# A change to a kernel

A Trainium2 kernel in raw Bass. Each change is traced through the code before it is run; then its result is given, and at the end why.

## The inputs

From the reference program:

~~~python
D_MODEL = 1024
BATCH = 1
SEQ = 1024
DEPTH = 1
DEC_BATCH = 1
DEC_SEQ = 512
PAST_LEN = 128
RWKV_HEAD = 64
RWKV_WIDTH = D_MODEL // 2
RWKV_HEADS = RWKV_WIDTH // RWKV_HEAD
DECAY_LORA = 64
ICLR_LORA = 64
GATE_LORA = 128
GN_EPS = 64e-5
MLA_HEADS = 8
QK_NOPE = 64
QK_ROPE = 32
V_HEAD = 64
Q_LORA = 768
KV_LORA = 256
ROPE_THETA = 10000.0
Q_BLOCK = 128
N_GROUPS = 4
EXPERTS_PER_GROUP = 8
N_EXPERTS = N_GROUPS * EXPERTS_PER_GROUP
TOP_K = 2
D_EXPERT = 256
MOE_BLOCK = 128
N_BRANCHES = 2
EPS = 1e-6
RWKV_COLS = 3 * RWKV_WIDTH + 2 * DECAY_LORA + 2 * ICLR_LORA + GATE_LORA
MLA_COLS = Q_LORA + KV_LORA + QK_ROPE
GATE_COLS = N_BRANCHES * D_MODEL
IN_COLS = RWKV_COLS + MLA_COLS + GATE_COLS
RWKV_SPLITS = (RWKV_WIDTH, 2 * RWKV_WIDTH, 3 * RWKV_WIDTH,
               3 * RWKV_WIDTH + DECAY_LORA, 3 * RWKV_WIDTH + 2 * DECAY_LORA,
               3 * RWKV_WIDTH + 2 * DECAY_LORA + ICLR_LORA,
               3 * RWKV_WIDTH + 2 * DECAY_LORA + 2 * ICLR_LORA)
~~~

The reference program's inputs, by name, type and shape:

~~~text
x_prompt: float32 [1, 1024, 1024]
x_sample: float32 [1, 512, 1024]
c_prompt: float32 [1, 1024]
c_sample: float32 [1, 1024]
w_ada: float32 [1, 1024, 6144]
b_ada: float32 [1, 6144]
norm1: float32 [1, 1024]
w_in: float32 [1, 1024, 5024]
shift_mu: float32 [1, 2, 1920]
decay_w0: float32 [1, 2, 512]
decay_up: float32 [1, 2, 64, 512]
iclr_a0: float32 [1, 2, 512]
iclr_up: float32 [1, 2, 64, 512]
gate_up: float32 [1, 128, 512]
k_k: float32 [1, 512]
k_a: float32 [1, 512]
r_k: float32 [1, 8, 64]
gn_w: float32 [1, 512]
gn_b: float32 [1, 512]
w_o_rwkv: float32 [1, 512, 1024]
q_a_norm: float32 [1, 768]
w_uq: float32 [1, 768, 768]
kv_a_norm: float32 [1, 256]
w_uk: float32 [1, 256, 512]
w_uv: float32 [1, 256, 512]
q_nope_norm: float32 [1, 64]
q_rope_norm: float32 [1, 32]
k_nope_norm: float32 [1, 64]
k_rope_norm: float32 [1, 32]
w_o_mla: float32 [1, 512, 1024]
b_merge: float32 [1, 2048]
w_out: float32 [1, 1024, 1024]
norm2: float32 [1, 1024]
w_rg: float32 [1, 1024, 4]
b_rg: float32 [1, 4]
w_re: float32 [1, 1024, 32]
b_re: float32 [1, 32]
w13: float32 [1, 32, 1024, 512]
w2: float32 [1, 32, 256, 1024]
~~~

## The kernel

This version passes the check below. Parts that the changes do not touch are left out, as marked.

~~~python
from contextlib import ExitStack
import numpy as np
import concourse.bass as bass
from concourse import mybir
ALU = mybir.AluOpType
ACT = mybir.ActivationFunctionType
AX = mybir.AxisListType
F32 = mybir.dt.float32
I32 = mybir.dt.int32
U32 = mybir.dt.uint32
F32R = mybir.dt.float32r
P = 128
D = 1024
DF = D // P
SEQS = (1024, 512)
TOK = sum(SEQS)
TT = TOK // P
NB = 512
NT = TOK // NB
# ... lines 20 to 28 left out
SHIFT1, SCALE1, GATE1, SHIFT2, SCALE2, GATE2 = range(6)
N_SHIFTED = 24
N_GATES = 16
class Chain:
    def __init__(self, eng, sem, base=0, i=None, per=0):
        self.eng, self.sem, self.base, self.i, self.per, self.n = eng, sem, base, i, per, 0
    def value(self):
        v = self.base + self.n
        return v if self.i is None else self.i * self.per + v
    def __call__(self, ins):
        self.n += 1
        ins.then_inc(self.sem, 1)
        self.eng.wait_ge(self.sem, self.value())
    def end(self):
        assert self.i is None or self.n == self.per, (self.n, self.per)
# ... lines 44 to 53 left out
    def sb(self, name, shape, dt=F32):
        return self.ctx.enter_context(self.nc.sbuf_tensor(name, shape, dt))
    def ps(self, name, shape, dt=F32):
        return self.ctx.enter_context(self.nc.psum_tensor(name, shape, dt))
    def sem(self, name):
        self.sems.append(self.nc.alloc_semaphore(name))
        return self.sems[-1]
def col(consts, name, k=0, n=None):
# ... lines 62 to 67 left out
def keep_busy(nc, consts, out, n):
    for _ in range(n):
        nc.tensor.matmul(out, consts["ident"][:], consts["p_end"][:].rearrange("p d f n -> p (d f n)"), start=True, stop=True)
# ... lines 71 to 92 left out
        pick = s.sb("mod_pick", [P, 2])
# ... lines 94 to 297 left out
def project_in_and_operands(nc, dram, consts, h_hi, h_lo):
# ... lines 299 to 301 left out
    with ExitStack() as ctx:
        s = Scope(nc, ctx)
        PAIRS = (N_SHIFTED + N_GATES) // 2
# ... lines 305 to 309 left out
        row = s.sb("p_row", [P, 2, TOK + 3])
# ... lines 311 to 322 left out
        WIDE = [P, RF, P]
# ... lines 324 to 326 left out
        e_in = [s.sb("e_in0", WIDE), th_w[1]]
        p_ex, p_inv = e_ex, e_in
        outs = s.sb("wkv_out", [P, 2, 2, RF, 4, CH])
        ps = s.ps("ps_in", [P, 2, NT, NB])
# ... lines 331 to 334 left out
        w_split = [s.sem(f"w_in_split{b}") for b in range(2)]
        w_loaded = [s.sem(f"w_in_loaded{b}") for b in range(2)]
        full = [[s.sem(f"in_full{b}{n}") for n in range(NT)] for b in range(2)]
        copied = [s.sem(f"in_copied{b}") for b in range(2)]
        mixed, mix_stored, ready, own = (s.sem("in_" + n) for n in ("mixed", "stored", "ready", "own"))
# ... lines 340 to 582 left out
        def _(dve):
# ... lines 584 to 608 left out
            def exponents(t, d):
                dve.wait_ge(m["thw_ready"], 2 * t + (d + 1))
                step(nc.vector.tensor_scalar(th_w[d][:], th_w[d][:], -0.5 * DECAY, -0.5 * DECAY, ALU.mult, ALU.add))
                flat = lambda x: x[:].rearrange("p f t -> p (f t)")
# ... lines 613 to 659 left out
HEADS = 8
BLK = 32
LEVELS = 5
def wkv_scan(nc, dram, consts):
    with ExitStack() as ctx:
# ... lines 665 to 672 left out
        blk = s.sb("block_selectors", [P, 4])
# ... lines 674 to 691 left out
        Q = s.ps("ps_wkv_q", [P, 2, 2, RF * CH])
        W = s.ps("ps_wkv_w", [P, H, CH])
        S = s.ps("ps_wkv_s", [P, 2, RF * CH])
        LV = s.ps("ps_wkv_levels", [P, 2, 2 * H, BLK])
        G = s.ps("ps_wkv_g", [P, 2, 512])
# ... lines 697 to 719 left out
        def decay(i, k, d, f):
            n, to = where(i + k, d), 1 - chunk(k, d)
# ... lines 722 to 1081 left out
        def _(dve):
# ... lines 1083 to 1090 left out
            def turned(dst, src):
                flat = lambda a: a.rearrange("p h t -> p (h t)")
# ... lines 1093 to 1180 left out
NOPE, ROPE = 64, 32
# ... lines 1182 to 1189 left out
def mla_project(nc, dram, consts):
    with ExitStack() as ctx:
# ... lines 1192 to 1298 left out
                mm = nc.tensor.matmul(ps_st[:, at:at + 1], lat_sum[:, t % 2, b], consts["ones"][:, 0:1], start=True, stop=True)
# ... lines 1300 to 1435 left out
        def _(pool):
            def rope_heads(t):
# ... lines 1438 to 1452 left out
                wide = [P, HEADS, ROPE]
# ... lines 1454 to 1568 left out
def attention(nc, dram, consts, om_t):
    with ExitStack() as ctx:
# ... lines 1571 to 1591 left out
        PAIRS = HEADS // 2
        K0, K1 = SEQS[0] // P, SEQS[1] // P
        rows = [(0, t, K0) for t in range(0, K0, QT)] + [(SEQS[0], K0 + t, K1) for t in range(0, K1, QT)]
        groups = [(pair,) + row for pair in range(PAIRS) for row in rows]
        of_group = lambda nk: [((j,), h) for j in range(QT) for h in range(2)] if nk == K0 else [(tuple(range(QT)), h) for h in range(2)]
        units = [(g,) + unit for g, group in enumerate(groups) for unit in of_group(group[3])]
        N, G = len(units), len(groups)
# ... lines 1599 to 1608 left out
        K, Q = 0, 1
        parts = [(0, h, kind, at) for h in range(2) for kind, at in ((K, half_0), (Q, half_0), (K, half_1))]
        split_at, needed = {}, {}
        for pair in range(PAIRS):
            own = [(1, 0, Q, half_1), (3, 1, Q, half_1), (5, 0, K, last), (7, 0, Q, last), (9, 1, K, last), (11, 1, Q, last)]
# ... lines 1614 to 1642 left out
        def _(pe):
            def scores(n):
# ... lines 1645 to 1650 left out
                for c in range(2):
                    row = P * (t + js[c % len(js)])
# ... lines 1653 to 1671 left out
            def values(g, i):
# ... lines 1673 to 1745 left out
        def _(dve):
# ... lines 1747 to 1768 left out
            def inverse(n):
# ... lines 1770 to 1778 left out
                    ins = nc.vector.tensor_scalar(inv_wide[:, g % 2, 2 * j + h], consts["ones"][:, 0:64], inv[:, n % 2, c:c + 1], None, ALU.mult)
# ... lines 1780 to 1799 left out
EXPERTS, GROUPS, PER_GROUP = 32, 4, 8
ROUTER = GROUPS + EXPERTS
def finish_and_merge(nc, dram, consts, om_t, merged):
    with ExitStack() as ctx:
# ... lines 1804 to 1807 left out
        GB, RB, PITCH = 4, 3, 4
# ... lines 1809 to 1814 left out
        gate = s.sb("branch_gate", [P, GB, NB])
# ... lines 1816 to 1821 left out
        ps = s.ps("ps_branch", [P, 2, NB])
# ... lines 1823 to 1828 left out
        g_in = [s.sem(f"fm_gate_in{b}") for b in range(GB)]
# ... lines 1830 to 1993 left out
        def _(dve):
# ... lines 1995 to 2060 left out
            for u in range(len(units)):
# ... lines 2062 to 2082 left out
                if u == half + 4:
# ... lines 2084 to 2092 stand in the diff
        w2 = consts["w2_tile"]
        w_now = w2[:].rearrange("p b k d -> p (b k) d")
        w_r = s.sb("w_router", [P, DF, ROUTER])
        b_r = s.sb("b_router", [P, ROUTER])
# ... lines 2097 to 2099 left out
        h2 = s.sb("h2_tile", [P, 2, D])
# ... lines 2101 to 2111 stand in the diff
        x1_stored = [s.sem(f"x1_stored{n}") for n in range(NT)]
# ... lines 2113 to 2157 left out
        def _(pool):
            pool.dma_start(norm2, dram["norm2"][:].partition_broadcast(P)).then_inc(m["norm_in"], 16)
            pool.wait_ge(consts["mod_stored"], 16 * TT)
            for q in range(2):
                for j, part in enumerate((GATE1, SHIFT2, SCALE2)):
                    row = (part * 2 + q) * DF
# ... lines 2164 to 2168 left out
        def _(pe):
            def part(t, n, k):
# ... lines 2171 to 2186 left out
            def turn(t):
# ... lines 2188 to 2192 left out
                mm.then_inc(m["t_full"], 1)
            def route(t):
                pe.wait_ge(m["t_copied"], t + 1)
                if t > 0:
                    pe.wait_ge(m["r_done"], t)
# ... lines 2198 to 2203 stand in the diff
            for t in range(2, TT):
                pe.wait_ge(m["staged"], t + 1)
                pe.wait_ge(m["x1_ready"], t - 1)
# ... lines 2207 to 2218 stand in the diff
                if t >= 2:
                    act.wait_ge(m["full"], t - 1)
                nc.scalar.copy(stage_hi[:, t % 2], tile(t)).then_inc(m["hi_ready"], 1)
            def copy_turned(t):
                act.wait_ge(m["t_full"], t + 1)
# ... lines 2224 to 2233 left out
            for t in range(TT):
# ... lines 2235 to 2244 left out
                nc.scalar.activation(st[:, b, 2:3], st[:, b, 1:2], ACT.Sqrt).then_inc(m["sqrt"], 1)
# ... lines 2246 to 2249 left out
        def _(dve):
# ... lines 2251 to 2259 stand in the diff
                dve.wait_ge(m["w_hi_ready"], k + 1)
                nc.vector.tensor_tensor(w_lo[:, k], w_now[:, k % 4], w_hi[:, k].bitcast(F32), ALU.subtract).then_inc(m["w_split"], 1)
            dve.wait_ge(m["norm_in"], 16)
            for q in range(2):
# ... lines 2264 to 2279 stand in the diff
                nc.vector.reciprocal(st[:, b, 2:3], st[:, b, 2:3]).then_inc(m["inverse"], 1)
                dve.wait_ge(m["inverse"], t + 1)
                if t == 0:
                    dve.wait_ge(m["gain2"], 2)
                nc.vector.scalar_tensor_tensor(out=by_chunk(h2[:, b]), in0=tile(t), scalar=st[:, b, 2:3], in1=by_chunk(rows[:, q, 2]),
                                               op0=ALU.mult, op1=ALU.mult).then_inc(m["h2_scaled"], 1)
                dve.wait_ge(m["h2_scaled"], t + 1)
# ... lines 2287 to 2298 stand in the diff
STATIC = OWN + 2
FAR = 1e30
TABLES = {}
_n = 0
for _name, _w in (("rank_groups", GROUPS), ("rank_experts", EXPERTS), ("full_at", TT - 1), ("expert_no", EXPERTS), ("over_no", OVER),
                  ("pick", TOP * TT), ("row_no", MB), ("block_no", BLOCKS), ("before", P)):
    TABLES[_name] = (_n, _w)
    _n += _w
NTABLES = _n
def route_and_experts(nc, dram, consts, merged, logits, weight):
    with ExitStack() as ctx:
        s = Scope(nc, ctx)
        G, E, T, F2, HK = GROUPS, EXPERTS, TT, D_EXPERT // P, DF // 2
        KT = TOP * T
        def table(name):
            first, width = TABLES[name]
            return consts["tables"][:, first:first + width]
        SLOTS = NT + 1
        raw = s.sb("w13_now", [P, DF, 2 * D_EXPERT])
        gates = s.sb("gate2_broadcast", [P, 2, D])
        row_gate = s.sb("row_gate", [P, 2, D])
        gate_part = consts["latents_then_v"]
        row_w = s.sb("row_weights", [P, BLOCKS, 2])
        row_w_now = s.sb("row_weights_now", [P, 2, 2])
        no_row = s.sb("no_row", [P, 1])
        w2 = consts["w2_tile"]
        xb = s.sb("xb", [P, 2, D])
        xt_hi, xt_lo = s.sb("xb_high", [P, 2, DF, P], F32R), s.sb("xb_low", [P, 2, DF, P], F32R)
        th = s.sb("gate_tanh", [P, D_EXPERT])
# ... lines 2328 to 2334 stand in the diff
        ps_h = [s.ps(f"ps_hidden{b}", [P, 2 * D_EXPERT]) for b in range(2)]
        ps_ht = s.ps("ps_hidden_t", [P, F2, P])
        ps_ids = s.ps("ps_ids", [P, 512])
        early = ExitStack()
        e = Scope(nc, early)
        first = e.sb("w13_first", [P, DF, 2 * D_EXPERT])
# ... lines 2341 to 2361 stand in the diff
        x_in, from_ready, to_ready, stored, weights_ready = (pair(n) for n in ("x_in", "from_ready", "to_ready", "stored", "weights_ready"))
# ... lines 2363 to 2384 left out
        def _(sp):
# ... lines 2386 to 2425 left out
                    load_w2(ts[b], b, e[b])
# ... lines 2427 to 2438 stand in the diff
                                        bounds_check=TOK - 1, oob_is_err=False).then_inc(x_in[b], 16)
# ... lines 2440 to 2451 left out
            for t in range(STATIC + 4):
# ... lines 2453 to 2459 stand in the diff
                    store(t - 4)
            def body(i, ts):
                for b in range(2):
                    pool.wait_ge(x_in[b], (OWN // 2) * 16 + 16 * i)
                    alone(pool, m["unread"])
                    nc.gpsimd.tensor_copy(from_now[:, b:b + 1], row_from[:, bass.ds(2 * i + (OWN + b), 1)]).then_inc(from_ready[b], 1)
# ... lines 2466 to 2475 left out
                for b in range(2):
                    pool.wait_ge(stored[0], (OWN // 2) * 16 + 16 * i + 16 * b)
                    alone(pool, m["unread"])
                    pool.wait_ge(stored[1], (OWN // 2) * 16 + 16 * i)
                    alone(pool, m["unread"])
                    nc.gpsimd.tensor_copy(to_now[:, b:b + 1], row_to[:, bass.ds(2 * i + (OWN + b), 1)]).then_inc(to_ready[b], 1)
# ... lines 2482 to 2484 left out
                    scatter(b, to_now[:, b:b + 1])
# ... lines 2486 to 2505 stand in the diff
                if not isinstance(t, int) or t >= 2:
                    pe.wait_ge(m["x_hi"], t - 1)
                    pe.wait_ge(m["x_lo"], t - 1)
# ... lines 2509 to 2512 left out
                for k in range(DF):
                    mm = nc.tensor.transpose(ps_xy[b][:, k // 4, P * (k % 4):P * (k % 4) + P], xb[:, b, P * k:P * k + P], consts["ident"][:])
                mm.then_inc(m["turned"], 1)
# ... lines 2516 to 2522 stand in the diff
                    if plain:
# ... lines 2524 to 2540 left out
            def out_of_hidden(t, b, x_turned):
# ... lines 2542 to 2544 left out
                pe.wait_ge(m["x_lo"], t + x_turned)
# ... lines 2546 to 2550 left out
            for t in range(STATIC):
# ... lines 2552 to 2557 stand in the diff
                turn_hidden(t)
            out_of_hidden(STATIC - 1, 1, 1)
# ... lines 2560 to 2566 left out
                    out_of_hidden(ts[b], b, 1)
# ... lines 2568 to 2576 stand in the diff
                if not isinstance(t, int) or t >= 2:
# ... lines 2578 to 2592 left out
            def gate(t, b):
                act.wait_ge(m["h_full"], t + 1)
                if not isinstance(t, int) or t >= 1:
                    act.wait_ge(m["hidden"], t)
                nc.scalar.activation(th[:], ps_h[b][:, 0:D_EXPERT], ACT.Tanh, scale=0.5).then_inc(m["tanh"], 1)
# ... lines 2598 to 2639 left out
            for b in range(2):
                act.wait_ge(stored[b], 8 * STATIC)
# ... lines 2642 to 2645 left out
        @block.vector
# ... lines 2647 to 2689 stand in the diff
            dve.wait_ge(m["ratio"], 1)
            do(V.tensor_scalar(part, ratio, 1.0, None, ALU.add))
            do(V.reciprocal(part, part))
# ... lines 2693 to 2705 stand in the diff
            do(V.tensor_tensor(away, ends, over, ALU.subtract))
            do(V.scalar_tensor_tensor(out=away, in0=away, scalar=float(OWN - 1), in1=table("expert_no"), op0=ALU.add, op1=ALU.subtract))
            do(V.tensor_tensor(prod, hot, each(away), ALU.mult))
            do(V.tensor_reduce(flat(shift), prod, AX.X, ALU.add))
            do(V.tensor_tensor(full_c, rank.unsqueeze(2).to_broadcast([P, KT, TT - 1]), table("full_at").unsqueeze(1).to_broadcast([P, KT, TT - 1]), ALU.is_ge))
            do(V.tensor_reduce(full, full_c, AX.X, ALU.add))
            do(V.scalar_tensor_tensor(out=row, in0=full, scalar=-float(MB), in1=rank, op0=ALU.mult, op1=ALU.add))
# ... lines 2713 to 2719 stand in the diff
                V.tensor_tensor(block_hot[:, c, 0], block_hot[:, c, 1], table("pick")[:, c].unsqueeze(2).to_broadcast([P, T, BLOCKS]), ALU.mult).then_inc(m["own"], 1)
                do.n += 1
                do(V.tensor_tensor(block_hot[:, c, 1], block_hot[:, c, 1], weight[:, k].unsqueeze(2).to_broadcast([P, T, BLOCKS]), ALU.mult))
# ... lines 2723 to 2748 stand in the diff
                    dve.sem_inc(m["x_lo"], 1)
                    return
                V.tensor_tensor(xt_lo[:, b].rearrange("p (a k) t -> p a (k t)", a=2), ps_xy[b][:],
                                xt_hi[:, b].bitcast(F32).rearrange("p (a k) t -> p a (k t)", a=2), ALU.subtract).then_inc(m["x_lo"], 1)
            def weights_low(t, b, h):
                dve.wait_ge(m["w_hi"], 2 * t - 2 * PLAIN + (h + 1))
                V.tensor_tensor(w_lo[b][:, ks(h)], w13_at[slot(t, b)][:, ks(h)], w_hi[b][:, ks(h)].bitcast(F32), ALU.subtract).then_inc(m["w_lo"], 1)
            def gate(t, b):
                dve.wait_ge(m["tanh"], t + 1)
                V.scalar_tensor_tensor(out=th[:], in0=th[:], scalar=1.0, in1=ps_h[b][:, 0:D_EXPERT], op0=ALU.add, op1=ALU.mult).then_inc(m["gated"], 1)
                dve.wait_ge(m["gated"], t + 1)
                if not isinstance(t, int) or t >= 1:
                    dve.wait_ge(m["ht_full"], t)
                V.scalar_tensor_tensor(out=hid[:], in0=th[:], scalar=0.5, in1=ps_h[b][:, D_EXPERT:2 * D_EXPERT], op0=ALU.mult,
                                       op1=ALU.mult).then_inc(m["hidden"], 1)
            def keep_output(t, b):
                dve.wait_ge(m["y_full"], t + 1)
                if not isinstance(t, int) or t >= 2:
# ... lines 2767 to 2780 stand in the diff
                    keep_output(t - 1, 1 - b)
            keep_output(STATIC - 1, 1)
# ... lines 2783 to 2793 left out
def encoder(nc, dram):
    with ExitStack() as ctx:
        s = Scope(nc, ctx)
        consts = {
            "cols": s.sb("cols", [P, NCOLS]),
            "ident": s.sb("ident", [P, P]),
            "ones": s.sb("ones", [P, P]),
            "mod": s.sb("mod", [P, 6, 2, DF]),
            "scale1": s.sb("scale1", [P, 2, DF]),
# ... lines 2803 to 2812 left out
        consts["latents_then_v"] = s.sb("latents_then_v", [P, 1024])
# ... lines 2814 to 2816 left out
        consts["w13_in"] = [[s.sem(f"moe_w13_in{n}{h}") for h in range(2)] for n in range(NT + 2)]
# ... lines 2818 to 2830 stand in the diff
        weight = s.sb("weight", [P, TOP, TT])
        route_and_experts(nc, dram, consts, merged, logits, weight)
INTERNAL = {
    "mod_rows": (96, P),
# ... lines 2835 to 2843 left out
def _tiles(w, width):
    K, M = w.shape
    return np.ascontiguousarray(w.reshape(K // P, P, M // width, width).transpose(2, 1, 0, 3))
def _lay_out(inputs):
    a = {k: np.asarray(v) for k, v in inputs.items()}
    one = {k: v[0] for k, v in a.items() if k not in ("x_prompt", "x_sample", "c_prompt", "c_sample")}
# ... lines 2850 to 2856 left out
    wide = np.zeros((D, P), w_in.dtype)
    wide[:, 64:96] = w_in[:, rw + q + kv:rw + q + kv + rope]
    out["w_in"] = _tiles(np.concatenate([w_in[:, :rw], wide, w_in[:, rw:rw + q + kv], w_in[:, rw + q + kv + rope:]], 1), P)
    def columns(v, width):
        v = v.reshape(-1)
        full = np.zeros((width, P), np.float32)
# ... lines 2863 to 2876 left out
def more_layouts(out, one):
# ... lines 2878 to 2889 left out
    tables = np.zeros((P, NTABLES), np.float32)
# ... lines 2891 to 2926 left out
    dram = {k: nc.dram_tensor(f"in_{k}", v.shape, mybir.dt.from_np(v.dtype), kind="ExternalInput").ap() for k, v in arrays.items()}
    for k, shape in INTERNAL.items():
        dram[k] = nc.dram_tensor(k, shape, INTERNAL_TYPES.get(k, F32), kind="Internal").ap()
# ... lines 2930 to 2934 left out
~~~

## The check

Each version is built for the chip and then run in the instruction-level simulator with its race detector on. The run must end, and the outputs must be finite and agree with the reference within bounds. A version can fail by a data race, a semaphore race, a deadlock, NaN or inf, wrong values, a read of memory that it has not written, or a refusal by the build. The simulator fills memory that was never written with NaN and refuses most reads of bytes that still belong to an earlier tile.

## Change 1, to the kernel above

~~~diff
--- before.py
+++ after.py
@@ -2084,9 +2084,24 @@
                     oa_low(1)
                 if u == half + 10:
                     oa_low(2)
+TOP = 2
+MB = P
+def routes_of(area):
+    at, out = 0, {}
+    for name, shape in (("hot", (TOP, TT, EXPERTS)), ("rank", (TOP, TT)), ("expert", (TOP, TT)), ("g_in", (TT, GROUPS)), ("ratio", (TT,)), ("counts", (EXPERTS,))):
+        n = int(np.prod(shape))
+        part = area[:, at:at + n]
+        if len(shape) == 3:
+            part = part.rearrange("p (k t e) -> p k t e", k=shape[0], t=shape[1])
+        elif len(shape) == 2:
+            part = part.rearrange("p (k t) -> p k t", k=shape[0])
+        out[name], at = part, at + n
+    return out
 def w13_slot(merged, n):
     return merged[:, :, NB * n:NB * n + NB]
 def output_and_router(nc, dram, consts, merged, logits):
+    G, E, T = GROUPS, EXPERTS, TT
+    own = consts["routes"]
     with ExitStack() as ctx:
         s = Scope(nc, ctx)
         w_hi, w_lo = s.sb("w_out_high", [P, DF, D], F32R), s.sb("w_out_low", [P, DF, D], F32R)
@@ -2101,11 +2116,22 @@
         h2_t = s.sb("h2_turned", [P, DF, P])
         st = s.sb("x1_stat", [P, 2, 3])
         norm2 = h2_t[:].rearrange("p k t -> p (k t)")
+        before, not_before = s.sb("before_high", [P, P], F32R), s.sb("not_before_high", [P, P], F32R)
+        hots = s.sb("tile_hots", [P, 2, E], F32R)
+        own_hot = s.sb("own_row_hot", [P, TOP, MB], F32R)
+        own_pick = s.sb("own_pick", [P, TOP, 2, E], F32R)
+        g_hot, g_far = s.sb("tile_group_hot", [P, G]), s.sb("tile_group_far", [P, G])
+        e_in, e_one = s.sb("tile_experts", [P, E]), s.sb("tile_expert_hot", [P, E])
+        best = s.sb("tile_best", [P, 5])
+        ranked_hot = s.sb("tile_ranked", [P, TOP, E])
+        own_place, own_vacant = s.sb("own_place", [P, E]), s.sb("own_vacant", [P, E])
         ps = [s.ps(f"ps_out{b}", [P, 2, 512]) for b in range(2)]
         ps_t = s.ps("ps_h2_t", [P, 2, 512])
         ps_r = s.ps("ps_router", [P, 512])
+        ps_own = s.ps("ps_own_rows", [P, 512])
+        own_ids, ranks = ps_own[:, 0:2 * E], ps_own[:, 256:256 + E]
         m = {n: s.sem("out_" + n) for n in ("router_in", "norm_in", "own", "gain2", "hi_ready", "staged", "full", "scaled", "x1_ready", "squared", "sqrt_in",
-                                            "sqrt", "inverse", "h2_scaled", "h2_ready", "t_full", "t_copied", "r_full", "r_done", "w_hi_ready", "w_split", "tables_in")}
+                                            "sqrt", "inverse", "h2_scaled", "h2_ready", "t_full", "t_copied", "r_full", "r_done", "w_hi_ready", "w_split", "tables_in", "before", "hots", "ranked", "own_hot", "own_full", "counted", "placed")}
         w_loaded = [s.sem(f"w_out_loaded{b}") for b in range(4)]
         x_loaded = [s.sem(f"out_x_loaded{b}") for b in range(2)]
         rows_loaded = [s.sem(f"out_rows{q}") for q in range(2)]
@@ -2198,6 +2224,16 @@
                 for k in range(DF):
                     mm = nc.tensor.matmul(ps_r[:, 0:ROUTER], h2_t[:, k], w_r[:, k], start=(k == 0), stop=(k == DF - 1))
                 mm.then_inc(m["r_full"], 1)
+            def rank(t):
+                pe.wait_ge(m["hots"], t + 1)
+                if t > 0:
+                    nc.tensor.matmul(ranks, not_before[:], hots[:, (t - 1) % 2], start=False, stop=True, skip_group_check=True)
+                nc.tensor.matmul(ranks, before[:], hots[:, t % 2], start=(t == 0), stop=True, skip_group_check=True).then_inc(m["ranked"], 1)
+            def own_rows(t):
+                pe.wait_ge(m["own_hot"], t + 1)
+                for k in range(TOP):
+                    mm = nc.tensor.matmul(own_ids, own_hot[:, k], own_pick[:, k].rearrange("p a e -> p (a e)"), start=False, stop=True, skip_group_check=True)
+                mm.then_inc(m["own_full"], 1)
             keep_busy(nc, consts, ps_t[:, 0, 0:2 * RF * TOK // CH], 10)
             first_tiles()
             turn(0)
@@ -2207,12 +2243,23 @@
                 half(t, 0)
                 if t == 2:
                     pe.wait_ge(m["router_in"], 32)
+                if t >= 4:
+                    own_rows(t - 4)
+                if t >= 3:
+                    rank(t - 3)
                 route(t - 2)
                 half(t, 1).then_inc(m["full"], 1)
                 turn(t - 1)
+            own_rows(TT - 4)
+            rank(TT - 3)
             route(TT - 2)
             turn(TT - 1)
             route(TT - 1)
+            for t in range(TT - 3, TT):
+                own_rows(t)
+                if t + 1 < TT:
+                    rank(t + 1)
+            nc.tensor.matmul(ranks, not_before[:], hots[:, (TT - 1) % 2], start=False, stop=True, skip_group_check=True).then_inc(m["counted"], 1)
         @block.scalar
         def _(act):
             def stage_high(t):
@@ -2251,9 +2298,46 @@
             def stage_low(t):
                 dve.wait_ge(m["hi_ready"], t + 1)
                 nc.vector.tensor_tensor(stage_lo[:, t % 2], tile(t), stage_hi[:, t % 2].bitcast(F32), ALU.subtract).then_inc(m["staged"], 1)
+            V = nc.vector
+            do = Chain(dve, m["own"])
+            table = lambda name: consts["tables"][:, TABLES[name][0]:TABLES[name][0] + TABLES[name][1]]
+            by_group = lambda x: x.rearrange("p (g e) -> p g e", g=G)
+            to_group = lambda x: x.unsqueeze(2).to_broadcast([P, G, PER_GROUP])
             def keep_logits(t):
                 dve.wait_ge(m["r_full"], t + 1)
-                nc.vector.tensor_tensor(logits[:, t], ps_r[:, 0:ROUTER], b_r[:], ALU.add).then_inc(m["r_done"], 1)
+                V.tensor_tensor(logits[:], ps_r[:, 0:ROUTER], b_r[:], ALU.add).then_inc(m["r_done"], 1)
+                dve.wait_ge(m["r_done"], t + 1)
+            def first_of(hot, one, values, top, rank):
+                do(V.scalar_tensor_tensor(out=one, in0=values, scalar=top, in1=rank, op0=ALU.is_equal, op1=ALU.mult))
+                do(V.tensor_reduce(best[:, 4:5], one, AX.X, ALU.max))
+                do(V.tensor_scalar(hot, one, best[:, 4:5], None, ALU.is_equal))
+            def pick(t):
+                groups, experts = logits[:, 0:G], logits[:, G:G + E]
+                g_max, e_max, e_max2 = (best[:, n:n + 1] for n in range(3))
+                do(V.tensor_reduce(g_max, groups, AX.X, ALU.max))
+                do(V.tensor_scalar(own["g_in"][:, t], groups, g_max, None, ALU.subtract))
+                first_of(g_hot[:], g_hot[:], groups, g_max, table("rank_groups"))
+                do(V.tensor_scalar(g_far[:], g_hot[:], FAR, -FAR, ALU.mult, ALU.add))
+                do(V.tensor_tensor(by_group(e_in[:]), by_group(experts), to_group(g_hot[:]), ALU.mult))
+                do(V.tensor_tensor(by_group(e_in[:]), by_group(e_in[:]), to_group(g_far[:]), ALU.add))
+                do(V.tensor_reduce(e_max, e_in[:], AX.X, ALU.max))
+                first_of(own["hot"][:, 0, t], e_one[:], e_in[:], e_max, table("rank_experts"))
+                do(V.scalar_tensor_tensor(out=e_in[:], in0=own["hot"][:, 0, t], scalar=-3 * FAR, in1=e_in[:], op0=ALU.mult, op1=ALU.add))
+                do(V.tensor_reduce(e_max2, e_in[:], AX.X, ALU.max))
+                first_of(own["hot"][:, 1, t], e_one[:], e_in[:], e_max2, table("rank_experts"))
+                V.tensor_tensor(hots[:, t % 2], own["hot"][:, 0, t], own["hot"][:, 1, t], ALU.add).then_inc(m["hots"], 1)
+                do(V.tensor_tensor(own["ratio"][:, t:t + 1], e_max2, e_max, ALU.subtract))
+            def own_row(t):
+                hot = own["hot"][:, :, t]
+                dve.wait_ge(m["ranked"], t + 1)
+                do(V.tensor_tensor(ranked_hot[:], hot, ranks.unsqueeze(1).to_broadcast([P, TOP, E]), ALU.mult))
+                do(V.tensor_reduce(own["rank"][:, :, t], ranked_hot[:], AX.X, ALU.add))
+                for k in range(TOP):
+                    do(V.tensor_scalar(own_hot[:, k], table("row_no"), own["rank"][:, k, t:t + 1], None, ALU.is_equal))
+                do(V.tensor_scalar(own_pick[:, :, 0], hot, float(t), None, ALU.mult))
+                V.tensor_scalar(own_pick[:, :, 1], hot, table("pick")[:, 0:1], None, ALU.mult).then_inc(m["own_hot"], 1)
+                do(V.tensor_tensor(ranked_hot[:], hot, table("expert_no").unsqueeze(1).to_broadcast([P, TOP, E]), ALU.mult))
+                do(V.tensor_reduce(own["expert"][:, :, t], ranked_hot[:], AX.X, ALU.add))
             stage_low(0)
             stage_low(1)
             for k in range(DF):
@@ -2264,16 +2348,22 @@
                 dve.wait_ge(rows_loaded[q], 48)
                 nc.vector.tensor_tensor(rows[:, q, 2], rows[:, q, 2], norm2, ALU.mult).then_inc(m["gain2"], 1)
             dve.wait_ge(m["router_in"], 32)
+            dve.wait_ge(m["tables_in"], 16)
+            do(V.tensor_copy(before[:], table("before")))
+            do(V.tensor_scalar(not_before[:], table("before"), -1.0, 1.0, ALU.mult, ALU.add))
             for t in range(TT):
                 b, q = t % 2, seq(t)
+                if t >= 3:
+                    own_row(t - 3)
+                if t >= 2:
+                    keep_logits(t - 2)
+                    pick(t - 2)
                 dve.wait_ge(m["full"], t + 1)
                 nc.vector.tensor_tensor(tile(t).rearrange("p (a k) c -> p a k c", a=2), ps[b][:].rearrange("p a (k c) -> p a k c", c=P),
                                         rows[:, q, 0].rearrange("p (a k c) -> p a k c", a=2, c=P), ALU.mult).then_inc(m["scaled"], 1)
                 dve.wait_ge(m["scaled"], t + 1)
                 dve.wait_ge(x_loaded[b], 16 * (t // 2) + 16)
                 nc.vector.tensor_tensor(tile(t), tile(t), by_chunk(x[:, b]), ALU.add).then_inc(m["x1_ready"], 1)
-                if t >= 2:
-                    keep_logits(t - 2)
                 dve.wait_ge(m["squared"], t + 1)
                 nc.vector.tensor_scalar(st[:, b, 1:2], st[:, b, 0:1], 1.0 / D, EPS, ALU.mult, ALU.add).then_inc(m["sqrt_in"], 1)
                 dve.wait_ge(m["sqrt"], t + 1)
@@ -2287,12 +2377,22 @@
                 nc.vector.tensor_tensor(h2[:, b], h2[:, b], rows[:, q, 1], ALU.add).then_inc(m["h2_ready"], 1)
                 if t + 2 < TT:
                     stage_low(t + 2)
-            for t in range(TT - 2, TT):
-                keep_logits(t)
-            dve.wait_ge(m["tables_in"], 16)
-TOP = 2
+            keep_logits(TT - 2)
+            own_row(TT - 3)
+            pick(TT - 2)
+            own_row(TT - 2)
+            keep_logits(TT - 1)
+            pick(TT - 1)
+            own_row(TT - 1)
+            dve.wait_ge(m["own_full"], TT)
+            do(V.tensor_scalar(own_vacant[:], own_ids[:, E:2 * E], 0.5, float(2 * TOP * TOK), ALU.is_lt, ALU.mult))
+            do(V.scalar_tensor_tensor(out=own_place[:], in0=own_ids[:, 0:E], scalar=float(P), in1=own_vacant[:], op0=ALU.mult, op1=ALU.add))
+            do(V.scalar_tensor_tensor(out=own_place[:], in0=own_ids[:, E:2 * E], scalar=-1.0, in1=own_place[:], op0=ALU.add, op1=ALU.add))
+            V.tensor_copy(consts["row_from"][:, 0:E], own_place[:]).then_inc(m["placed"], 1)
+            dve.wait_ge(m["counted"], 1)
+            V.tensor_copy(own["counts"], ranks).then_inc(m["placed"], 1)
+            dve.wait_ge(m["placed"], 2)
 D_EXPERT = 256
-MB = P
 OWN = EXPERTS
 OVER = (TOK * TOP - 1) // MB // 2 * 2 + 2
 BLOCKS = OWN + OVER
@@ -2328,7 +2428,7 @@
         hid = s.sb("hidden", [P, D_EXPERT])
         hid_t = s.sb("hidden_turned", [P, 2, F2, P])
         yb = s.sb("yb_tile", [P, 2, D])
-        row_from, row_to = (s.sb("row_" + n, [P, BLOCKS], I32) for n in ("from", "to"))
+        own, row_from, row_to = consts["routes"], consts["row_from"], s.sb("row_to", [P, BLOCKS], I32)
         from_now, to_now = (s.sb(f"row_{n}_now", [P, 2], I32) for n in ("from", "to"))
         block_i = s.sb("over_experts", [P, OVER + 1], I32)
         ps_xy = [s.ps(f"ps_xy{b}", [P, 2, 512]) for b in range(2)]
@@ -2341,21 +2441,20 @@
         w13_at = [w13_slot(merged, n) for n in range(NT)] + [raw[:], first[:]]
         view = lambda name, *shape: e.sb("route_" + name, [P] + list(shape))[:]
         row_hot, block_hot = view("row_hot", KT, MB), view("block_hot", KT, 2, BLOCKS)
-        g_max, g_sum, p_grp, e_max, e_max2, ratio, part = (view(n, T) for n in ("gmax", "gsum", "pgrp", "emax", "emax2", "ratio", "part"))
-        g_exp, g_hot, g_far = (view(n, T, G) for n in ("gexp", "ghot", "gfar"))
-        e_in, value = (view(n, T, E) for n in ("ein", "value"))
-        hot, prod = (view(n, TOP, T, E) for n in ("hot", "prod"))
-        hots, sums = view("hots", T, E), view("sums", T + 1, E)
+        g_sum, p_grp, part = (view(n, T) for n in ("gsum", "pgrp", "part"))
+        prod = view("prod", TOP, T, E)
+        hot, g_exp, ratio = own["hot"], own["g_in"], own["ratio"]
+        rank, expert = (own[n].rearrange("p k t -> p (k t)") for n in ("rank", "expert"))
         over_c, over, ends, away = view("over_all", E, TT - 1), view("over", E), view("ends", E), view("away", E)
         ended, block_e = view("ended", OVER, E), view("block_e", OVER + 1)
-        rank, expert, shift, full, row, blk = (view(n, KT) for n in ("rank", "expert", "shift", "full", "row", "blk"))
+        shift, full, row, blk = (view(n, KT) for n in ("shift", "full", "row", "blk"))
         full_c = view("full_all", KT, TT - 1)
         place, place_part, vacant = (view(n, BLOCKS) for n in ("place", "place_part", "vacant"))
         early.close()
         w_hi, w_lo = [None, None], [None, None]
         for b in (1, 0):
             w_hi[b], w_lo[b] = s.sb(f"w13_high{b}", [P, DF, 2 * D_EXPERT], F32R), s.sb(f"w13_low{b}", [P, DF, 2 * D_EXPERT], F32R)
-        m = {n: s.sem("moe_" + n) for n in ("own", "g_in", "g_exp", "r_in", "ratio", "hots", "counted", "hot_rows", "ids_full", "ids", "blocks", "routed",
+        m = {n: s.sem("moe_" + n) for n in ("own", "g_exp", "ratio", "hot_rows", "ids_full", "ids", "blocks", "routed",
                                             "unread", "cleared", "turned", "x_hi", "x_lo", "w_hi", "w_lo", "h_full", "tanh", "gated", "hidden", "ht_full", "hid_t",
                                             "y_full", "y_kept", "gates_in", "row_weights", "part_weighed", "weighed", "row_gated")}
         pair = lambda n: [s.sem(f"moe_{n}{b}") for b in range(2)]
@@ -2427,12 +2526,7 @@
             over_pairs(sp, body)
         @block.gpsimd
         def _(pool):
-            nc.gpsimd.memset(xb[:], 0.0).then_inc(m["cleared"], 1)
-            for q in range(2):
-                row = (GATE2 * 2 + q) * DF
-                pool.dma_start(gates[:, q], dram["mod_rows"][row:row + DF, :].rearrange("f p -> (f p)").partition_broadcast(P)).then_inc(m["gates_in"], 16)
-            pool.wait_ge(m["cleared"], 1)
-            pool.wait_ge(m["ids"], 1)
+            pool.wait_ge(m["cleared"], 2)
             rows_at = lambda offset: bass.IndirectOffsetOnAxis(ap=offset.bitcast(U32), axis=0)
             def gather(b, offset):
                 pool.indirect_dma_start(out=xb[:, b], out_offset=None, in_=dram["h2"], in_offset=rows_at(offset),
@@ -2453,7 +2547,13 @@
                 if t < STATIC:
                     if t >= 2:
                         pool.wait_ge(m["turned"], t - 1)
+                    if t == OWN:
+                        pool.wait_ge(m["ids"], 1)
                     gather(t % 2, row_from[:, t:t + 1])
+                if t == 1:
+                    for q in range(2):
+                        line = (GATE2 * 2 + q) * DF
+                        pool.dma_start(gates[:, q], dram["mod_rows"][line:line + DF, :].rearrange("f p -> (f p)").partition_broadcast(P)).then_inc(m["gates_in"], 16)
                 if 3 <= t < STATIC + 3:
                     gate_rows(t - 3, (t - 3) % 2)
                 if t >= 4:
@@ -2486,20 +2586,15 @@
             over_pairs(pool, body)
         @block.tensor
         def _(pe):
-            pe.wait_ge(m["hots"], 1)
-            ranks, counts = ps_h[0][:, 0:T * E], ps_h[1][:, 0:E]
-            nc.tensor.matmul(ranks, table("before"), hots.rearrange("p t e -> p (t e)"), start=True, stop=False)
-            nc.tensor.matmul(ranks, consts["ones"][:], sums[:, 0:T].rearrange("p t e -> p (t e)"), start=False, stop=True)
-            nc.tensor.matmul(counts, consts["ones"][:], sums[:, T], start=True, stop=True).then_inc(m["counted"], 1)
             def keep_busy(n):
                 for _ in range(n):
                     nc.tensor.matmul(ps_xy[0][:, 0, 0:NTABLES], consts["ident"][:], consts["tables"][:], start=True, stop=True)
-            keep_busy(10)
-            for k in range(TOP):
-                pe.wait_ge(m["hot_rows"], k + 1)
-                for c in range(T * k, T * k + T):
-                    mm = nc.tensor.matmul(ps_ids[:, 0:2 * BLOCKS], row_hot[:, c], block_hot[:, c].rearrange("p a n -> p (a n)"), start=(c == 0), stop=(c == KT - 1))
-            mm.then_inc(m["ids_full"], 1)
+            def row_lists():
+                for k in range(TOP):
+                    pe.wait_ge(m["hot_rows"], k + 1)
+                    for c in range(T * k, T * k + T):
+                        mm = nc.tensor.matmul(ps_ids[:, 0:2 * BLOCKS], row_hot[:, c], block_hot[:, c].rearrange("p a n -> p (a n)"), start=(c == 0), stop=(c == KT - 1))
+                mm.then_inc(m["ids_full"], 1)
             keep_busy(6)
             def turn(t, b):
                 pe.wait_ge(x_in[b], turn_no(t, b))
@@ -2516,7 +2611,8 @@
             def into_hidden(t, b):
                 plain = isinstance(t, int) and t < PLAIN
                 pe.wait_ge(m["x_hi"], t + 1)
-                pe.wait_ge(m["x_lo"], t + 1)
+                if not plain:
+                    pe.wait_ge(m["x_lo"], t + 1)
                 if not isinstance(t, int) or t >= 2:
                     pe.wait_ge(m["hidden"], t - 1)
                 for h in range(2):
@@ -2552,6 +2648,8 @@
                 b = t % 2
                 if t + 1 < STATIC:
                     turn(t + 1, 1 - b)
+                if t == 1:
+                    row_lists()
                 into_hidden(t, b)
                 if t >= 1:
                     out_of_hidden(t - 1, 1 - b, 3 if t + 1 < STATIC else 1)
@@ -2568,9 +2666,7 @@
             over_pairs(pe, body)
         @block.scalar
         def _(act):
-            act.wait_ge(m["g_in"], 1)
             nc.scalar.activation(g_exp, g_exp, ACT.Exp).then_inc(m["g_exp"], 1)
-            act.wait_ge(m["r_in"], 1)
             nc.scalar.activation(ratio, ratio, ACT.Exp).then_inc(m["ratio"], 1)
             def rows_high(t, b):
                 act.wait_ge(m["turned"], t + 1)
@@ -2647,43 +2743,11 @@
         def _(dve):
             V = nc.vector
             do = Chain(dve, m["own"])
-            groups, experts = logits[:, :, 0:G], logits[:, :, G:G + E]
-            wide = lambda x, n: x.unsqueeze(2).to_broadcast([P, T, n])
-            do(V.tensor_reduce(g_max, groups, AX.X, ALU.max))
-            V.tensor_tensor(g_exp, groups, wide(g_max, G), ALU.subtract).then_inc(m["g_in"], 1)
-            def first_of(hot, values, best, rank, n):
-                do(V.tensor_tensor(hot, values, wide(best, n), ALU.is_equal))
-                do(V.tensor_tensor(hot, hot, rank.unsqueeze(1).to_broadcast([P, T, n]), ALU.mult))
-                do(V.tensor_reduce(part, hot, AX.X, ALU.max))
-                do(V.tensor_tensor(hot, hot, wide(part, n), ALU.is_equal))
-            first_of(g_hot, groups, g_max, table("rank_groups"), G)
-            do(V.tensor_scalar(g_far, g_hot, FAR, -FAR, ALU.mult, ALU.add))
-            for g in range(G):
-                part_e = slice(g * PER_GROUP, (g + 1) * PER_GROUP)
-                V.tensor_tensor(e_in[:, :, part_e], experts[:, :, part_e], g_hot[:, :, g:g + 1].to_broadcast([P, T, PER_GROUP]), ALU.mult).then_inc(m["own"], 1)
-                do.n += 1
-            dve.wait_ge(m["own"], do.n)
-            for g in range(G):
-                part_e = slice(g * PER_GROUP, (g + 1) * PER_GROUP)
-                V.tensor_tensor(e_in[:, :, part_e], e_in[:, :, part_e], g_far[:, :, g:g + 1].to_broadcast([P, T, PER_GROUP]), ALU.add).then_inc(m["own"], 1)
-                do.n += 1
-            dve.wait_ge(m["own"], do.n)
-            do(V.tensor_reduce(e_max, e_in, AX.X, ALU.max))
-            first_of(hot[:, 0], e_in, e_max, table("rank_experts"), E)
-            do(V.tensor_scalar(value, hot[:, 0], -3 * FAR, None, ALU.mult))
-            do(V.tensor_tensor(e_in, e_in, value, ALU.add))
-            do(V.tensor_reduce(e_max2, e_in, AX.X, ALU.max))
-            first_of(hot[:, 1], e_in, e_max2, table("rank_experts"), E)
-            do(V.tensor_tensor(hots, hot[:, 0], hot[:, 1], ALU.add))
-            do(V.memset(sums[:, 0], 0.0))
-            for j in range(T):
-                do(V.tensor_tensor(sums[:, j + 1], sums[:, j], hots[:, j], ALU.add))
-            dve.sem_inc(m["hots"], 1)
-            V.tensor_tensor(ratio, e_max2, e_max, ALU.subtract).then_inc(m["r_in"], 1)
+            for b in range(2):
+                V.memset(xb[:, b], 0.0).then_inc(m["cleared"], 1)
+            counts = own["counts"]
             each = lambda x: x.unsqueeze(1).unsqueeze(1).to_broadcast([P, TOP, T, E])
             flat = lambda x: x.rearrange("p (k t) -> p k t", k=TOP)
-            do(V.tensor_tensor(prod, hot, each(table("expert_no")), ALU.mult))
-            do(V.tensor_reduce(flat(expert), prod, AX.X, ALU.add))
             dve.wait_ge(m["g_exp"], 1)
             do(V.tensor_reduce(g_sum, g_exp, AX.X, ALU.add))
             do(V.reciprocal(p_grp, g_sum))
@@ -2693,13 +2757,6 @@
             do(V.tensor_tensor(weight[:, 0], p_grp, part, ALU.mult))
             do(V.tensor_tensor(weight[:, 1], weight[:, 0], ratio, ALU.mult))
             do(V.tensor_scalar(no_row[:], table("pick")[:, 0:1], -float(TOK + 1), None, ALU.add))
-            dve.wait_ge(m["counted"], 1)
-            ranks, counts = ps_h[0][:, 0:T * E], ps_h[1][:, 0:E]
-            for k in range(TOP):
-                V.tensor_tensor(prod[:, k], hot[:, k], ranks.rearrange("p (t e) -> p t e", t=T), ALU.mult).then_inc(m["own"], 1)
-                do.n += 1
-            dve.wait_ge(m["own"], do.n)
-            do(V.tensor_reduce(flat(rank), prod, AX.X, ALU.add))
             do(V.tensor_tensor(over_c, counts.unsqueeze(2).to_broadcast([P, E, TT - 1]), table("full_at").unsqueeze(1).to_broadcast([P, E, TT - 1]), ALU.is_gt))
             do(V.tensor_reduce(over, over_c, AX.X, ALU.add))
             do(V.tensor_tensor_scan(ends, consts["ones"][:, 0:E], over, 0.0, ALU.mult, ALU.add))
@@ -2713,7 +2770,7 @@
             do(V.tensor_tensor(shift, shift, full, ALU.add))
             do(V.scalar_tensor_tensor(out=shift, in0=full, scalar=1.0, in1=shift, op0=ALU.min, op1=ALU.mult))
             do(V.tensor_tensor(blk, expert, shift, ALU.add))
-            for k in range(TOP):
+            def block_rows(k):
                 c = slice(T * k, T * k + T)
                 do(V.tensor_tensor(block_hot[:, c, 1], blk[:, c].unsqueeze(2).to_broadcast([P, T, BLOCKS]),
                                    table("block_no").unsqueeze(1).to_broadcast([P, T, BLOCKS]), ALU.is_equal))
@@ -2723,26 +2780,27 @@
                 do(V.tensor_tensor(row_hot[:, c], row[:, c].unsqueeze(2).to_broadcast([P, T, MB]),
                                    table("row_no").unsqueeze(1).to_broadcast([P, T, MB]), ALU.is_equal))
                 dve.sem_inc(m["hot_rows"], 1)
-            dve.wait_ge(m["ids_full"], 1)
-            do(V.tensor_scalar(vacant, ps_ids[:, 0:BLOCKS], 0.5, None, ALU.is_lt))
-            do(V.scalar_tensor_tensor(out=place, in0=vacant, scalar=float(2 * TOK + 1), in1=ps_ids[:, 0:BLOCKS], op0=ALU.mult, op1=ALU.add))
-            do(V.tensor_scalar(place_part, place, float(TOK + 1), -float(TOK), ALU.is_ge, ALU.mult))
-            do(V.scalar_tensor_tensor(out=place, in0=place, scalar=-1.0, in1=place_part, op0=ALU.add, op1=ALU.add))
-            do(V.scalar_tensor_tensor(out=place, in0=vacant, scalar=float(TOK), in1=place, op0=ALU.mult, op1=ALU.add))
-            V.tensor_copy(row_from[:], place).then_inc(m["ids"], 1)
-            do(V.scalar_tensor_tensor(out=place_part, in0=vacant, scalar=no_row[:], in1=place, op0=ALU.mult, op1=ALU.add))
-            do(V.tensor_copy(row_to[:], place_part))
-            do(V.tensor_scalar(place_part, place, float(SEQS[0]), None, ALU.is_ge))
-            do(V.tensor_tensor(row_w[:, :, 1], place_part, ps_ids[:, BLOCKS:2 * BLOCKS], ALU.mult))
-            do(V.tensor_tensor(row_w[:, :, 0], ps_ids[:, BLOCKS:2 * BLOCKS], row_w[:, :, 1], ALU.subtract))
-            dve.sem_inc(m["row_weights"], 1)
-            do(V.tensor_tensor(ended, table("over_no").unsqueeze(2).to_broadcast([P, OVER, E]), ends.unsqueeze(1).to_broadcast([P, OVER, E]), ALU.is_ge))
-            do(V.tensor_reduce(block_e[:, 0:OVER], ended, AX.X, ALU.add))
-            do(V.tensor_scalar(block_e[:, 0:OVER], block_e[:, 0:OVER], float(E - 1), None, ALU.min))
-            do(V.tensor_copy(block_e[:, OVER:OVER + 1], ends[:, E - 1:E]))
-            V.tensor_copy(block_i[:], block_e).then_inc(m["blocks"], 1)
-            dve.wait_ge(m["blocks"], 1)
-            dve.sem_inc(m["routed"], 1)
+            def keep_lists():
+                dve.wait_ge(m["ids_full"], 1)
+                do(V.tensor_scalar(vacant, ps_ids[:, 0:BLOCKS], 0.5, None, ALU.is_lt))
+                do(V.scalar_tensor_tensor(out=place, in0=vacant, scalar=float(2 * TOK + 1), in1=ps_ids[:, 0:BLOCKS], op0=ALU.mult, op1=ALU.add))
+                do(V.tensor_scalar(place_part, place, float(TOK + 1), -float(TOK), ALU.is_ge, ALU.mult))
+                do(V.scalar_tensor_tensor(out=place, in0=place, scalar=-1.0, in1=place_part, op0=ALU.add, op1=ALU.add))
+                do(V.scalar_tensor_tensor(out=place, in0=vacant, scalar=float(TOK), in1=place, op0=ALU.mult, op1=ALU.add))
+                V.tensor_copy(row_from[:, OWN:BLOCKS], place[:, OWN:BLOCKS]).then_inc(m["ids"], 1)
+                do(V.scalar_tensor_tensor(out=place_part, in0=vacant, scalar=no_row[:], in1=place, op0=ALU.mult, op1=ALU.add))
+                do(V.tensor_copy(row_to[:], place_part))
+                do(V.tensor_scalar(place_part, place, float(SEQS[0]), None, ALU.is_ge))
+                do(V.tensor_tensor(row_w[:, :, 1], place_part, ps_ids[:, BLOCKS:2 * BLOCKS], ALU.mult))
+                do(V.tensor_tensor(row_w[:, :, 0], ps_ids[:, BLOCKS:2 * BLOCKS], row_w[:, :, 1], ALU.subtract))
+                dve.sem_inc(m["row_weights"], 1)
+                do(V.tensor_tensor(ended, table("over_no").unsqueeze(2).to_broadcast([P, OVER, E]), ends.unsqueeze(1).to_broadcast([P, OVER, E]), ALU.is_ge))
+                do(V.tensor_reduce(block_e[:, 0:OVER], ended, AX.X, ALU.add))
+                do(V.tensor_scalar(block_e[:, 0:OVER], block_e[:, 0:OVER], float(E - 1), None, ALU.min))
+                do(V.tensor_copy(block_e[:, OVER:OVER + 1], ends[:, E - 1:E]))
+                V.tensor_copy(block_i[:], block_e).then_inc(m["blocks"], 1)
+                dve.wait_ge(m["blocks"], 1)
+                dve.sem_inc(m["routed"], 1)
             def rows_low(t, b):
                 dve.wait_ge(m["x_hi"], t + 1)
                 if isinstance(t, int) and t < PLAIN:
@@ -2767,14 +2825,20 @@
                     dve.wait_ge(stored[b], turn_no(t, b) - 16)
                 dve.wait_ge(m["row_gated"], t + 1)
                 V.tensor_tensor(yb[:, b].rearrange("p (a x) -> p a x", a=2), ps_xy[b][:], row_gate[:, b].rearrange("p (a x) -> p a x", a=2), ALU.mult).then_inc(m["y_kept"], 1)
+            block_rows(0)
             rows_low(0, 0)
+            rows_low(1, 1)
+            gate(0, 0)
+            block_rows(1)
+            keep_lists()
             for t in range(STATIC):
                 b = t % 2
-                if t + 1 < STATIC:
+                if 1 <= t < STATIC - 1:
                     rows_low(t + 1, 1 - b)
                     if t + 1 >= PLAIN:
                         weights_low(t + 1, 1 - b, 1)
-                gate(t, b)
+                if t >= 1:
+                    gate(t, b)
                 if PLAIN <= t + 2 < STATIC:
                     weights_low(t + 2, b, 0)
                 if t >= 1:
@@ -2818,13 +2882,15 @@
         merged = s.sb("merged_t", [P, DF, TOK])
         consts["room"] = merged[:].rearrange("p k t -> p (k t)")
         mla_project(nc, dram, consts)
-        logits = s.sb("logits", [P, TT, ROUTER])
+        logits = s.sb("logits", [P, ROUTER])
         consts["tables"] = s.sb("tables", [P, NTABLES])
         with ExitStack() as inner:
             i = Scope(nc, inner)
             om_t = i.sb("om_t", [P, RF, TOK])
             attention(nc, dram, consts, om_t)
             finish_and_merge(nc, dram, consts, om_t, merged)
+        consts["routes"] = routes_of(consts["latents_then_v"][:])
+        consts["row_from"] = s.sb("row_from", [P, BLOCKS], I32)
         consts["w2_tile"] = s.sb("w2_tile", [P, 2, D_EXPERT // P, D])
         consts["w2_in"] = [s.sem(f"moe_w2_in{b}") for b in range(2)]
         output_and_router(nc, dram, consts, merged, logits)
~~~

### Trace

1. Hunks in order.
- `routes_of` carves hot (768), rank (24), expert (24), g_in (48), ratio (12), counts (32) out of `latents_then_v`.
- `output_and_router` gets new SBUF tiles, PSUM `ps_own` [P,512] with `own_ids` = cols 0:64 and `ranks` = cols 256:288, and semaphores before, hots, ranked, own_hot, own_full, counted, placed.
- PE: `rank(t)`, `own_rows(t)`, their calls in the tile loop and tail, a final counting matmul.
- DVE: `keep_logits` with a self-wait, `pick`, `own_row`, `before`/`not_before` setup, tail that writes `row_from[:, 0:E]` and counts.
- `route_and_experts`: `row_from`, hot, rank, expert, g_exp, ratio now come from consts; g_in, r_in, hots, counted removed.
- Pool: xb memset moved to DVE, `gates` DMA moved to t == 1, `ids` wait moved to t == OWN.
- PE: `row_lists` at t == 1; `x_lo` wait skipped for plain blocks.
- ACT: two waits removed. DVE: `block_rows`, `keep_lists` reordered.
- `encoder`: `logits` is [P, ROUTER]; `routes`, `row_from` added.

2. Space. The routes area is 768+24+24+48+12+32 = 908 ≤ 1024 columns. PSUM in `output_and_router`: `ps` 2×2 banks, `ps_t` 2, `ps_r` 1, `ps_own` 1, total 8, exactly the banks there are. `ps_own` is 512 fp32, one 2 KiB bank, so `own_ids` and `ranks` share one bank on all 128 partitions. New SBUF is about 4 KiB; the total cannot be formed from the printed lines.

3. PE order. t=2: route(0). t=3: rank(0), route(1). t=4: own_rows(0), rank(1), route(2). t=11: own_rows(7), rank(8), route(9). Tail: own_rows(8), rank(9), route(10), turn(11), route(11), own_rows(9), rank(10), own_rows(10), rank(11), own_rows(11), count. ranked reaches 12, own_full 12, counted 1.

4. DVE order. t=2: keep_logits(0), pick(0). t=3: own_row(0), keep_logits(1), pick(1). t=11: own_row(8), keep_logits(9), pick(9). Tail as printed. Is there a cycle? own_row(0) needs ranked 1; rank(0) needs hots 1 from pick(0) at DVE t=2, after route(0) at PE t=2. keep_logits(1) needs route(1), after rank(0) at PE t=3, whose entry waits are `staged` ≥ 4 and `x1_ready` ≥ 2. `stage_low(3)` is at DVE t=1, done. PE t=4 needs `staged` ≥ 5 (stage_low(4) at end of DVE t=2), `x1_ready` ≥ 3, own_hot 1 (DVE t=3 start), hots 2 (pick(1)). All arrive. Tail: keep_logits(10), own_row(9) needs rank(9), issued before route(10); pick(10); own_row(10) needs rank(10), behind route(11) and own_rows(9); route(11) needs r_done ≥ 11 and t_copied 12, h2_ready(11) coming from DVE t=11. keep_logits(11), pick(11), rank(11), own_row(11) follow. No cycle appears among printed lines.

5. Written-bits of `ps_own`. The first matmul is rank(0) with `start=(t == 0)`. The Trainium skill, PSUM — Partial Sum Buffer, states that a first matmul clears the bits of the whole bank on the quadrants it writes, and a later group on disjoint columns then overwrites at its first write. own_rows(0) k=0 finds clear bits and overwrites, later ones add. `ranks` after rank(t) = sum of all earlier tiles plus `before`·hots(t), provided `not_before` = 1 − `before`. The idiom holds.

6. Bank sharing between PE and DVE. DVE reads `ranks` in own_row(t) first op, after `ranked` ≥ t+1. PE's next writes to the bank are own_rows(t), gated by `pe.wait_ge(m["own_hot"], t + 1)`, and rank(t+1), issued behind it. own_hot is raised later than the `do`-chained read. The preceding write own_rows(t−1) sits before rank(t) in PE order, and matmuls complete in program order. Tail reads of `own_ids` follow `own_full` ≥ 12, but the count matmul is issued right after own_rows(11) with no wait: `nc.tensor.matmul(ranks, not_before[:], hots[:, (TT - 1) % 2], ...).then_inc(m["counted"], 1)`. DVE meanwhile runs `own_vacant` from `own_ids[:, E:2 * E]` after only `dve.wait_ge(m["own_full"], TT)`; `dve.wait_ge(m["counted"], 1)` comes four instructions later. PE write to cols 256:288 and DVE read of cols 0:64 lie in the same bank and quadrants, unordered. The same page states that disjoint columns of one bank × quadrant still collide between a TensorE write and a VectorE read. This is a PSUM bank conflict at the end of `output_and_router`.

7. `before`/`not_before`: written by `do` before the loop; rank(0) waits hots 1, raised by a later DVE op after the chain waits. Ordered. The semaphore "before" is unused.

8. `hots[:, t % 2]`. pick(t) overwrites the slot of t−2, last read by rank(t−1) via `not_before`. In the loop own_row(t−1) with ranked ≥ t precedes pick(t); in the tail own_row(9) precedes pick(10), own_row(10) precedes pick(11). Closed.

9. `own_hot`, `own_pick`. own_row(t) overwrites what own_rows(t−1) read; ranked ≥ t+1 comes from rank(t), behind own_rows(t−1) on PE. Closed. `own_pick[:, :, 1]` and `hots` writes are not `do`-chained, but their DVE neighbours touch other bytes; the next write of `own_pick` follows the ranked wait.

10. `logits` single slot: keep_logits(t+1) overwrites after pick(t), whose reads are all `do`-chained. `best`: the final `do` on ratio completes before the next pick. The count of `m["own"]` assumes no other user of "own" in this block; those lines are left out.

11. Values. `own_pick[...,1]` holds pick[:,0] (place uses −1, so p+1), `own_pick[...,0]` holds t; both small integers. place = 128·t + p, vacant adds 6144, beyond `bounds_check=TOK - 1`. A row with rank ≥ 128 matches no `row_no`. F32R tiles are written by DVE directly, as with `w_lo` in the printed code, and the matmul pairs are F32R on both sides.

12. Aliasing in `route_and_experts`. `gate_part = consts["latents_then_v"]` shares bytes with routes. Last reads: `hot`, `expert`, `rank`, `counts`, `ratio` occur in the DVE preamble before `block_rows(0)`; `block_rows` reads `blk`, `row`, `weight`. Writers of `gate_part` are left out.

13. `early.close()` frees `row_hot`, `block_hot`, `place` for reuse by `w_hi`, `w_lo`. `routed` now rises later; who waits on it is left out. PE: turn(2) at t=1 needs x_lo ≥ 1, then `row_lists` waits hot_rows 2; DVE gives block_rows(1) after gate(0,0), which needs into_hidden(0), earlier. rows_low(1,1) needs turn(1), issued at PE t=0. No cycle. `out_of_hidden(0, 1, 3)` needs x_lo 3 from rows_low(2) after keep_lists, which needs ids_full from row_lists, earlier on PE. Closed.

14. Removed ACT waits rely on the block boundary after `dve.wait_ge(m["placed"], 2)`; `cleared` ≥ 2 matches two memsets.

15. Weighing. No build refusal or deadlock is found in printed lines. The count matmul and the `own_ids` reads of step 6 are unordered on every schedule and share one bank × quadrant, met before anything in `route_and_experts`. The forecast is a data race by PSUM bank conflict, with the reservation that a byte-level check would let it through.

Verdict before the run: it fails with a data race (chance of passing: 30 in 100).

### Result

The version failed with a data race.

~~~text
PsumBankConflict: PSUM bank conflict (core 0): DVE READ(ps_own_rows) and the earlier PE WRITE(ps_own_rows) both use PSUM bank 7, partitions 0-31, and nothing orders them: the earlier instruction is PE instruction #13759 and engine DVE is only synchronized with PE instructions through #13758.
Prior Instruction I-24499 :  PE Matmult out=[dt.float32@ps_own_rows_set+256:[[512, 128], [1, 32]]] in=[dt.float32r@tile_hots_set+32:[[64, 128], [1, 32]], dt.float32r@not_before_high_set:[[128, 128], [1, 128]]] start_tensor_calc=False stop_tensor_calc=True tile_size=(128, 128) tile_position=(0, 0)  update:S[out_counted]++1
Current Instruction I-25537 : DVE TensorScalarPtr wait:S[out_own_full]>=12 out=[dt.float32@own_vacant_set:[[32, 128], [1, 32]]] in=[dt.float32@ps_own_rows_set+32:[[512, 128], [1, 32]], 0.5, 6144] op0=AluOpType.is_lt reverse0=False op1=AluOpType.mult reverse1=False apply_transpose=False is_tensor_scalar_addr=False is_scalar_tensor_tensor=False is_tensor_tensor_scan=False negate_second_output=False  update:S[out_own]++1
~~~

## Trying a fix

Step 6 found this: I-24499 is the closing `ranks` matmul, PE #13759, one past the #13758 covered by `out_own_full` >= 12; I-25537 reads `own_ids` in bank 7. The reads need `counted`, so that existing wait moves ahead of them. No other printed place shows the slip.

~~~diff
--- before.py
+++ after.py
@@ -2386,9 +2386,9 @@
             own_row(TT - 1)
             dve.wait_ge(m["own_full"], TT)
+            dve.wait_ge(m["counted"], 1)
             do(V.tensor_scalar(own_vacant[:], own_ids[:, E:2 * E], 0.5, float(2 * TOP * TOK), ALU.is_lt, ALU.mult))
             do(V.scalar_tensor_tensor(out=own_place[:], in0=own_ids[:, 0:E], scalar=float(P), in1=own_vacant[:], op0=ALU.mult, op1=ALU.add))
             do(V.scalar_tensor_tensor(out=own_place[:], in0=own_ids[:, E:2 * E], scalar=-1.0, in1=own_place[:], op0=ALU.add, op1=ALU.add))
             V.tensor_copy(consts["row_from"][:, 0:E], own_place[:]).then_inc(m["placed"], 1)
-            dve.wait_ge(m["counted"], 1)
             V.tensor_copy(own["counts"], ranks).then_inc(m["placed"], 1)
             dve.wait_ge(m["placed"], 2)
~~~

The last PE write to `ps_own` now completes before any of the closing DVE reads. The count matmul needs nothing further from DVE, so the earlier wait closes no cycle, and counts and space stay unchanged. The remaining risk is a second fault behind this one in `route_and_experts`: reuse of `latents_then_v`, or of the `early` space now that `row_lists` runs later. Both depend on left-out lines; a pass is likelier than not. Chance of passing: 75 in 100.

The patched version passed the check.

The run confirms that with the `counted` wait moved up the version passes; the patched version was not run on a chip. The patch cures the fault: all four closing DVE reads of the bank now follow the last PE write to it. It gives up the overlap of the `own_ids` arithmetic and the `row_from` copy with the counting matmul. The `own_full` wait it keeps is now redundant, since `counted` is raised later in PE order.

## Why change 1 failed

The rule that decides the case comes from the Trainium skill, PSUM — Partial Sum Buffer: two engines on one bank × quadrant at once collide even on disjoint columns. Before the change the ranks and the counts lay in separate tiles, `ps_h[0]` and `ps_h[1]`, and one `counted` wait, raised by the last of those matmuls, stood ahead of the DVE reads of both.

A chip would be harmed too when the two overlap: that page gives a `PSUM_COLLISION` error and mostly wrong data for the reader, here row indices (not run).

The trace in hindsight. Step 6 decided it. One detail is false: step 13 writes `out_of_hidden(0, 1, 3)`, but at t = 1 `b` is 1 and the code passes `1 - b`, so the call is `out_of_hidden(0, 0, 3)`; the `x_lo` wait of 3, and so its conclusion, is unchanged. The result settles the reservation in step 15: the check goes by bank × quadrant, not by bytes. It also settles the bank total of step 2, since the build accepted `ps_own_rows` in bank 7. Steps 10, 12 and 13 rested on left-out lines, step 11 took `pick[:,0]` = p+1 from an unprinted table, and step 14 assumed the block boundary orders engines. The patched version passes, so these raise nothing in the simulator; on a chip, not run.

To carry over. When a change packs two matmul outputs into one PSUM bank × quadrant, check for every VectorE or ScalarE access to either one that it is ordered against every TensorE write there, one way or the other, including the tail after the loop, where the waits that paired them in the loop no longer apply.
